# A change to a kernel

A Trainium2 kernel in raw Bass for eight cores. Each change is traced through the code before it is run; then its result is given, and at the end why.

## The reference

~~~python
import math
import jax, jax.numpy as jnp
from jax import lax
import numpy as np
D_MODEL = 1024
BATCH = 4
SEQ = 4096
DEPTH = 2
D_MIX = D_MODEL
N_MIXERS = 4
D_GROUP = D_MIX // N_MIXERS
HEADS_PER_MIXER = 4
HEAD_DIM = D_GROUP // HEADS_PER_MIXER
CHUNK = 128
CONF_KERNEL = 31
POOL_WINDOWS = (2, 4, 8, 16)
SHORT_KERNEL = 3
N_EXPERTS = 16
N_EXPERT_GROUPS = 4
EXPERTS_PER_GROUP = N_EXPERTS // N_EXPERT_GROUPS
TOP_K = 2
D_EXPERT = 512
D_IN_GMLP = 2 * D_GROUP
D_IN_CONF = 2 * D_GROUP
D_IN_POOL = D_GROUP
D_IN_SCONV = 3 * D_GROUP
D_IN = D_IN_GMLP + D_IN_CONF + D_IN_POOL + D_IN_SCONV
ALPHA = (2 * DEPTH) ** 0.25
BETA = (8 * DEPTH) ** -0.25
LN_EPS = 1e-5
RMS_EPS = 1e-6
kernel_name = "hybrid_gmlp_conformer_pool_shortconv_sharedrouter_moe"
def layer_norm(x, g, b):
    xf = x.astype(jnp.float32)
    mu = jnp.mean(xf, -1, keepdims=True)
    var = jnp.mean(jnp.square(xf - mu), -1, keepdims=True)
    y = (xf - mu) * lax.rsqrt(var + LN_EPS)
    return (y * g.astype(jnp.float32) + b.astype(jnp.float32)).astype(x.dtype)
def group_rms_norm(y, g):
    B_, S_, _ = y.shape
    yf = y.astype(jnp.float32).reshape(B_, S_, N_MIXERS, D_GROUP)
    yf = yf * lax.rsqrt(jnp.mean(jnp.square(yf), -1, keepdims=True) + RMS_EPS)
    return (yf.reshape(B_, S_, D_MIX) * g.astype(jnp.float32)).astype(y.dtype)
def causal_depthwise_conv(x, w):
    K, C = w.shape
    return lax.conv_general_dilated(
        x, w[:, None, :].astype(x.dtype), window_strides=(1,),
        padding=[(K - 1, 0)], dimension_numbers=('NWC', 'WIO', 'NWC'),
        feature_group_count=C)
def spatial_gating_mixer(z, ln_g, ln_b, w_s, b_s):
    u, v = jnp.split(z, 2, axis=-1)
    v = layer_norm(v, ln_g, ln_b)
    B_, S_, _ = v.shape
    v = v.reshape(B_, S_ // CHUNK, CHUNK, HEADS_PER_MIXER, HEAD_DIM)
    mask = jnp.tril(jnp.ones((CHUNK, CHUNK), dtype=bool))
    w = jnp.where(mask, w_s, 0).astype(v.dtype)
    s = jnp.einsum('hts,bnshd->bnthd', w, v) + b_s.T[:, :, None].astype(v.dtype)
    return u * s.reshape(B_, S_, D_GROUP)
def conformer_conv_mixer(z, dw_w, dw_b, ln_g, ln_b, pw):
    a, g = jnp.split(z, 2, axis=-1)
    h = a * jax.nn.sigmoid(g)
    h = causal_depthwise_conv(h, dw_w) + dw_b.astype(h.dtype)
    h = jax.nn.silu(layer_norm(h, ln_g, ln_b))
    return h @ pw
def multiscale_pool_mixer(z, w_grp, scale):
    B_, S_, _ = z.shape
    G = len(POOL_WINDOWS)
    zg = z.astype(jnp.float32).reshape(B_, S_, G, HEAD_DIM)
    csum = jnp.pad(jnp.cumsum(zg, axis=1), ((0, 0), (1, 0), (0, 0), (0, 0)))
    windows = jnp.array(POOL_WINDOWS, dtype=jnp.int32)
    t = jnp.arange(S_, dtype=jnp.int32)[:, None]
    lo_idx = jnp.maximum(t + 1 - windows, 0)
    window_sum = csum[:, 1:] - csum[:, lo_idx, jnp.arange(G)]
    count = jnp.minimum(t + 1, windows).astype(jnp.float32)
    pooled = (window_sum / count[None, :, :, None] - zg).astype(z.dtype)
    y = jnp.einsum('bsgd,gde->bsge', pooled, w_grp).reshape(B_, S_, D_GROUP)
    return y * scale
def short_gated_conv_mixer(z, conv_w):
    b_gate, c_gate, h = jnp.split(z, 3, axis=-1)
    return b_gate * causal_depthwise_conv(c_gate * h, conv_w)
def hybrid_mixer(x, w_in, gm_ln_g, gm_ln_b, gm_w_s, gm_b_s, cf_dw_w, cf_dw_b,
                 cf_ln_g, cf_ln_b, cf_pw, pool_w, pool_scale, sc_w, mix_norm_g, w_o):
    z = x @ w_in
    o1 = D_IN_GMLP
    o2 = o1 + D_IN_CONF
    o3 = o2 + D_IN_POOL
    z_a, z_b, z_c, z_d = z[..., :o1], z[..., o1:o2], z[..., o2:o3], z[..., o3:]
    y = jnp.concatenate([
        spatial_gating_mixer(z_a, gm_ln_g, gm_ln_b, gm_w_s, gm_b_s),
        conformer_conv_mixer(z_b, cf_dw_w, cf_dw_b, cf_ln_g, cf_ln_b, cf_pw),
        multiscale_pool_mixer(z_c, pool_w, pool_scale),
        short_gated_conv_mixer(z_d, sc_w),
    ], axis=-1)
    return group_rms_norm(y, mix_norm_g) @ w_o
def grouped_moe(x, router_w, router_b, w_gate, w_up, w_down):
    B_, S_, D = x.shape
    xt = x.reshape(-1, D)
    logits = (xt @ router_w).astype(jnp.float32)
    sel = logits + router_b.astype(jnp.float32)
    grp = sel.reshape(-1, N_EXPERT_GROUPS, EXPERTS_PER_GROUP)
    grp_score = lax.top_k(grp, TOP_K)[0].sum(-1)
    best = jnp.argmax(grp_score, axis=-1)
    in_group = (jnp.arange(N_EXPERTS) // EXPERTS_PER_GROUP)[None, :] == best[:, None]
    masked = jnp.where(in_group, sel, -jnp.inf)
    _, idx = lax.top_k(masked, TOP_K)
    gates = jax.nn.softmax(jnp.take_along_axis(logits, idx, axis=-1), axis=-1)
    dense_gates = (jax.nn.one_hot(idx, N_EXPERTS, dtype=jnp.float32) * gates[..., None]).sum(1)
    y = jnp.zeros(xt.shape, jnp.float32)
    for e in range(N_EXPERTS):
        h = jax.nn.silu(xt @ w_gate[e]) * (xt @ w_up[e])
        y = y + dense_gates[:, e:e + 1] * (h @ w_down[e]).astype(jnp.float32)
    return y.astype(x.dtype).reshape(B_, S_, D)
def setup_inputs(seed: int = 0) -> dict:
    key = jax.random.key(seed)
    ks = jax.random.split(key, 24)
    L = DEPTH
    def nrm(k, shape, scale):
        return jax.random.normal(k, shape, jnp.float32) * scale
    return {
        "x": nrm(ks[0], (BATCH, SEQ, D_MODEL), 1.0),
        "w_in": nrm(ks[1], (L, D_MODEL, D_IN), D_MODEL ** -0.5),
        "gm_ln_g": 1.0 + nrm(ks[2], (L, D_GROUP), 0.02),
        "gm_ln_b": nrm(ks[3], (L, D_GROUP), 0.02),
        "gm_w_s": nrm(ks[4], (L, HEADS_PER_MIXER, CHUNK, CHUNK), CHUNK ** -0.5),
        "gm_b_s": 1.0 + nrm(ks[5], (L, HEADS_PER_MIXER, CHUNK), 0.02),
        "cf_dw_w": nrm(ks[6], (L, CONF_KERNEL, D_GROUP), CONF_KERNEL ** -0.5),
        "cf_dw_b": nrm(ks[7], (L, D_GROUP), 0.02),
        "cf_ln_g": 1.0 + nrm(ks[8], (L, D_GROUP), 0.02),
        "cf_ln_b": nrm(ks[9], (L, D_GROUP), 0.02),
        "cf_pw": nrm(ks[10], (L, D_GROUP, D_GROUP), D_GROUP ** -0.5),
        "pool_w": nrm(ks[11], (L, len(POOL_WINDOWS), HEAD_DIM, HEAD_DIM), HEAD_DIM ** -0.5),
        "pool_scale": 1.0 + nrm(ks[12], (L, D_GROUP), 0.02),
        "sc_w": nrm(ks[13], (L, SHORT_KERNEL, D_GROUP), SHORT_KERNEL ** -0.5),
        "mix_norm_g": 1.0 + nrm(ks[14], (L, D_MIX), 0.02),
        "w_o": nrm(ks[15], (L, D_MIX, D_MODEL), BETA * D_MIX ** -0.5),
        "ln1_g": 1.0 + nrm(ks[16], (L, D_MODEL), 0.02),
        "ln1_b": nrm(ks[17], (L, D_MODEL), 0.02),
        "router_w": nrm(ks[18], (D_MODEL, N_EXPERTS), D_MODEL ** -0.5),
        "router_b": nrm(ks[19], (N_EXPERTS,), 0.01),
        "exp_w_gate": nrm(ks[20], (L, N_EXPERTS, D_MODEL, D_EXPERT), D_MODEL ** -0.5),
        "exp_w_up": nrm(ks[21], (L, N_EXPERTS, D_MODEL, D_EXPERT), D_MODEL ** -0.5),
        "exp_w_down": nrm(ks[22], (L, N_EXPERTS, D_EXPERT, D_MODEL), BETA * D_EXPERT ** -0.5),
        "ln2_g": 1.0 + nrm(ks[23], (L, D_MODEL), 0.02),
        "ln2_b": nrm(jax.random.fold_in(ks[23], 1), (L, D_MODEL), 0.02),
    }
def reference(x, w_in, gm_ln_g, gm_ln_b, gm_w_s, gm_b_s, cf_dw_w, cf_dw_b, cf_ln_g,
              cf_ln_b, cf_pw, pool_w, pool_scale, sc_w, mix_norm_g, w_o, ln1_g, ln1_b,
              router_w, router_b, exp_w_gate, exp_w_up, exp_w_down, ln2_g, ln2_b):
    for l in range(DEPTH):
        m = hybrid_mixer(x, w_in[l], gm_ln_g[l], gm_ln_b[l], gm_w_s[l], gm_b_s[l],
                         cf_dw_w[l], cf_dw_b[l], cf_ln_g[l], cf_ln_b[l], cf_pw[l],
                         pool_w[l], pool_scale[l], sc_w[l], mix_norm_g[l], w_o[l])
        x = layer_norm(ALPHA * x + m, ln1_g[l], ln1_b[l])
        f = grouped_moe(x, router_w, router_b, exp_w_gate[l], exp_w_up[l], exp_w_down[l])
        x = layer_norm(ALPHA * x + f, ln2_g[l], ln2_b[l])
    return x
~~~

## The kernel

This version passes the check below. Parts that the changes do not touch are left out, as marked.

~~~python
from contextlib import ExitStack
import numpy as np
import concourse.bass as bass
import concourse.mybir as mybir
from concourse.bass_utils import run_bass_kernel_spmd
F32 = mybir.dt.float32
BF16 = mybir.dt.bfloat16
I32 = mybir.dt.int32
ALU = mybir.AluOpType
AF = mybir.ActivationFunctionType
AX = mybir.AxisListType
_DSZ = {F32: 4, BF16: 2, I32: 4}
L = 2
D = 1024
NCORES = 8
SEQ = 4096
TM = 2048
HALO = 128
T = TM + HALO
NT = T // 128
NE = 16
DE = 512
ALPHA = float((2 * L) ** 0.25)
LN_EPS = 1e-5
RMS_EPS = 1e-6
NB = 512
XNB = 512
XBLOCKS = [(0, 128)] + [(128 + i * XNB, XNB) for i in range(TM // XNB)]
MBLOCKS = [(0, 128)] + [(128 + i * NB, NB) for i in range(TM // NB)]
XOFF = []
# ... lines 31 to 34 left out
XT_COLS = _o
CAP = 384
CT = CAP // 128
NSLOT = NE * CAP
WING = [(0, 512), (512, 1024), (1024, 1280), (1280, 2048)]
NPP = 86
PP_DW = 0
PP_DWB = 62
PP_CLG = 64
PP_CLB = 66
PP_PSC = 68
PP_SCW = 70
PP_MG = 76
PP_BS = 82
class Ref:
    __slots__ = ("ap", "buf", "box")
    def __init__(self, ap, buf, box):
        self.ap = ap
        self.buf = buf
        self.box = box
    def v(self, fn):
        return Ref(fn(self.ap), self.buf, self.box)
class Buf:
    def __init__(self, handle, name, P, F, dtype):
        self.h = handle
        self.name = name
        self.P = P
        self.F = F
        self.dtype = dtype
        self.esz = _DSZ[dtype]
        self.entries = {}
        self.whole = False
    def __call__(self, f0=0, f1=None, p0=0, p1=None):
        if f1 is None:
            f1 = self.F
        if p1 is None:
            p1 = self.P
        assert 0 <= f0 < f1 <= self.F and 0 <= p0 < p1 <= self.P, (self.name, f0, f1, p0, p1)
        if self.whole:
            return Ref(self.h[p0:p1, f0:f1], self, (0, self.P, 0, self.F * self.esz))
        return Ref(self.h[p0:p1, f0:f1], self, (p0, p1, f0 * self.esz, f1 * self.esz))
class View:
    def __init__(self, buf, f0, dtype, F):
        self.b = buf
        self.off = f0 * buf.esz
        self.esz = _DSZ[dtype]
        self.F = F
        self.ap = buf.h[:, f0:f0 + F * self.esz // buf.esz].bitcast(dtype)
    def __call__(self, f0=0, f1=None, p0=0, p1=128):
        if f1 is None:
            f1 = self.F
        assert 0 <= f0 < f1 <= self.F
        if self.b.whole:
            return Ref(self.ap[p0:p1, f0:f1], self.b, (0, self.b.P, 0, self.b.F * self.b.esz))
        return Ref(self.ap[p0:p1, f0:f1], self.b, (p0, p1, self.off + f0 * self.esz, self.off + f1 * self.esz))
class Dram:
    def __init__(self, ap, name):
        self.ap = ap
        self.name = name
        self.entries = {}
    def rows(self, a, c):
        return Ref(self.ap, self, (0, 1, a, c))
def _ov(a, b):
    return a[0] < b[1] and b[0] < a[1] and a[2] < b[3] and b[2] < a[3]
def _cov(o, i):
    return o[0] <= i[0] and i[1] <= o[1] and o[2] <= i[2] and i[3] <= o[3]
TABLE_SLACK = 25.0
LAT = {"pe": 0.2, "act": 0.06, "dve": 0.06, "pool": 0.1, "sp": 0.05}
def _free(rf):
    n = 1
    for d in rf.ap.shape[1:]:
        n *= d
    return n
def _cost(E, w, r):
    n = max(_free(x) for x in list(w) + list(r)) if E.name != "pe" else _free(w[0])
    if E.name == "pe":
        f = 4.0 if r[0].ap.dtype == F32 else 1.0
        return f * (max(n, 60) / 2150.0 + 0.003)
    if E.name == "act":
        return 0.19 + n * 0.00083
    if E.name == "pool":
        return 0.1 + n * 0.0022
    return 0.1 + n * (0.00104 if len(r) > 1 else 0.0008)
def _bytes(w, r):
    rf = (list(r) + list(w))[0] if not w else w[0]
    n = 128
    for x in (list(w) + list(r)):
        if isinstance(x.buf, Dram):
            continue
        n = 128 * (x.box[3] - x.box[2])
        if x.ap.dtype == BF16:
            n *= 2
        break
    return n
class Op:
    __slots__ = ("E", "fn", "w", "r", "dma", "cost", "lat", "preds", "succs", "npred", "prio", "ready", "fin", "tab")
    def __init__(self, E, fn, w, r, dma, cost, lat, tab=None):
        self.E, self.fn, self.w, self.r, self.dma, self.cost, self.lat, self.tab = E, fn, w, r, dma, cost, lat, tab
# ... lines 133 to 168 left out
def arrange(ops, hop=0.12, dma_gbs=270.0):
    _link(ops)
    N = len(ops)
# ... lines 172 to 254 left out
    def __init__(self, name, eng):
        self.name = name
        self.e = eng
        self.sem = name
        self.ticket = 0
        self.seen = {}
# ... lines 261 to 276 left out
    def flush(self):
        ops, self.prog = self.prog, None
        order, starts, span = arrange(ops)
        self.spans.append(span)
        self.plan.append([(ops[n], starts[n]) for n in order])
        for n in order:
            o = ops[n]
            if o.dma is not None:
                self._dma(o.E, o.fn, o.dma[0], o.w, o.r, o.dma[2])
            else:
                self.op(o.E, o.fn, o.w, o.r)
# ... lines 288 to 303 left out
    def _waits(self, E, need):
        for sk, val in need.items():
            if E.seen.get(sk, 0) >= val:
                continue
            E.e.wait_ge(self.sems[sk], val)
            E.seen[sk] = val
            self.n_wait += 1
    def _record(self, reads, writes, sk, val):
        for wr in writes:
            ent = wr.buf.entries
            wb = wr.box
            dead = [k for k in ent if _cov(wb, k[0])]
            for k in dead:
                del ent[k]
            ent[(wb, sk, True)] = val
        for r in reads:
            r.buf.entries[(r.box, sk, False)] = val
    def replay(self, rec):
        rec()
    def op(self, E, fn, w=(), r=(), tab=None):
        if self.rec is not None:
            self.rec.append(lambda: self.op(E, fn, w, r, tab))
            return None
        if self.prog is not None:
            self.prog.append(Op(E, fn, tuple(w), tuple(r), None, _cost(E, w, r), LAT[E.name], tab))
            return None
        self._waits(E, self._collect(E, r, w, False))
        ins = fn(E.e)
        E.ticket += 1
        ins.then_inc(self.sems[E.sem], 1)
        self._record(r, w, E.sem, E.ticket)
        self.n_inst += 1
        return ins
    def dma(self, E, out, in_, semkey, w=(), r=(), group_left=0):
        self._dma(E, lambda e: e.dma_start(out=out, in_=in_), semkey, w, r, group_left)
    def scatter(self, out, idx, in_, semkey, w=(), r=(), group_left=0):
        self._dma(self.pool, lambda e: e.indirect_dma_start(
            out=out, out_offset=bass.IndirectOffsetOnAxis(ap=idx, axis=0), in_=in_, in_offset=None),
            semkey, w, r, group_left)
    def gather(self, out, in_, idx, semkey, w=(), r=(), group_left=0):
        self._dma(self.pool, lambda e: e.indirect_dma_start(
            out=out, out_offset=None, in_=in_, in_offset=bass.IndirectOffsetOnAxis(ap=idx, axis=0)),
            semkey, w, r, group_left)
    def branch_in(self, tag, bufs):
        engs = [self.pe, self.act, self.dve, self.pool, self.sp]
        saved = [(E.sem, E.ticket, dict(E.seen)) for E in engs], [(b, dict(b.entries)) for b in bufs]
        for E in engs:
            E.sem = E.name + tag
            E.ticket = 0
        return saved
# ... lines 354 to 382 left out
def build(n_layers=L, stop=None):
    nc = bass.Bass("TRN2", target_bir_lowering=False, dynamic_dma_scratch_size=8192)
    def din(name, shape):
        return nc.dram_tensor(name, list(shape), F32, kind="ExternalInput").ap()
    x_d = din("x", [T, D])
# ... lines 388 to 408 left out
    out_d = nc.dram_tensor("out", [TM, D], F32, kind="ExternalOutput").ap()
    xgD = Dram(nc.dram_tensor("xg", [NSLOT + 2 * T, D], BF16, kind="Internal").ap(), "xg")
    ygD = [Dram(nc.dram_tensor("yg%d" % l, [NSLOT, D], F32, kind="Internal").ap(), "yg%d" % l) for l in range(L)]
    with ExitStack() as st:
        allbufs = [xgD] + ygD
        def sb(name, F, dt=F32, P=128):
            h = st.enter_context(nc.sbuf_tensor("s_" + name, [P, F], dt))
            bf = Buf(h, name, P, F, dt)
            allbufs.append(bf)
            return bf
        def ps(name, F, dt=F32):
            h = st.enter_context(nc.psum_tensor(name, [128, F], dt))
            bf = Buf(h, name, 128, F, dt)
            bf.whole = True
            allbufs.append(bf)
            return bf
# ... lines 425 to 432 left out
        sems = {k: st.enter_context(nc.semaphore(k)) for k in semnames}
        em = Emitter(nc, sems)
        em.prog = []
        PE, ACT, DVE, POOL, SP = em.pe, em.act, em.dve, em.pool, em.sp
        xtok = sb("xtok", NT * D)
        xT = sb("xT", XT_COLS, BF16)
        wbuf = sb("wbuf", 24576, BF16)
        lnp = sb("lnp", 2048)
        bc3 = sb("bc3", 768)
# ... lines 442 to 457 left out
        SW = NB + 32
        NS = 9
        ZL0, CH0, TM0 = 0, 2, 4
        scr = sb("scr", NS * SW)
        scrb = sb("scrb", 5632, BF16)
        HBW = 30 + NB + 2
        hbb = sb("hbb", 2 * HBW, BF16)
        dg = sb("dg", 4 * 128, BF16)
        sm = sb("sm", 328)
        def SG(k, nb):
            return scr(k * SW, k * SW + nb)
        xbs = [(lambda a=0, c=D, k=k: scrb(1536 + k * D + a, 1536 + k * D + c)) for k in range(4)]
        rb = sb("rb", 10 * 64)
        gov = sb("gov", NT * NE)
        geff = sb("geff", 2 * NT)
        gai = sb("gai", 2 * NT, I32)
        sci = sb("sci", 2 * NT, I32)
        trash = sb("trash", 2 * NT)
        ebase = sb("ebase", NE)
        mka = sb("mka", 144, BF16)
# ... lines 478 to 484 left out
        def wmS(a=0, c=512):
            return scr(7 * SW + a, 7 * SW + c)
        ACC = [lambda a, c, p0=0, p1=128, k=k: scr((7 + k) * SW + a, (7 + k) * SW + c, p0, p1) for k in range(2)]
        def S(i, f0=0, f1=SW, p0=0, p1=128):
            return scr(i * SW + f0, i * SW + f1, p0, p1)
        B = [ps("pb%d" % i, 512) for i in range(6)]
        pTs = [ps("pT%d" % i, 1024, BF16) for i in range(2)]
        rbank = View(pTs[0], 0, F32, 512)
        def mm(out, lhsT, rhs, start, stop):
            em.op(PE, lambda e: e.matmul(out.ap, lhsT.ap, rhs.ap, start=start, stop=stop), w=[out], r=[lhsT, rhs])
        def act(out, in_, func, bias=None, scale=None, extra_r=()):
            kw = {}
            if bias is not None:
                kw["bias"] = bias.ap if isinstance(bias, Ref) else bias
            if scale is not None:
                kw["scale"] = scale.ap if isinstance(scale, Ref) else scale
            rr = [in_] + [a for a in (bias, scale) if isinstance(a, Ref)] + list(extra_r)
            em.op(ACT, lambda e: e.activation(out=out.ap, in_=in_.ap, func=func, **kw), w=[out], r=rr,
                  tab={AF.Ln: "ln", AF.Exp: "ln", AF.Silu: "silu", AF.Tanh: "silu"}.get(func))
        def tt(E, out, a, b, op):
            em.op(E, lambda e: e.tensor_tensor(out=out.ap, in0=a.ap, in1=b.ap, op=op), w=[out], r=[a, b])
        def ts(E, out, a, s1, op0, s2=None, op1=None):
            rr = [a] + [s for s in (s1, s2) if isinstance(s, Ref)]
            a1 = s1.ap if isinstance(s1, Ref) else s1
            a2 = s2.ap if isinstance(s2, Ref) else s2
            if op1 is None:
                em.op(E, lambda e: e.tensor_scalar(out=out.ap, in0=a.ap, scalar1=a1, scalar2=None, op0=op0), w=[out], r=rr)
            else:
                em.op(E, lambda e: e.tensor_scalar(out=out.ap, in0=a.ap, scalar1=a1, scalar2=a2, op0=op0, op1=op1),
                      w=[out], r=rr)
        def stt(E, out, a, s, b, op0, op1):
            rr = [a, b] + ([s] if isinstance(s, Ref) else [])
            sv = s.ap if isinstance(s, Ref) else s
            em.op(E, lambda e: e.scalar_tensor_tensor(out=out.ap, in0=a.ap, scalar=sv, in1=b.ap, op0=op0, op1=op1),
                  w=[out], r=rr)
        def zero(rf):
            em.op(DVE, lambda e: e.memset(rf.ap, 0.0), w=[rf])
        def cpy(E, out, in_):
            if E is ACT:
                em.op(E, lambda e: e.copy(out=out.ap, in_=in_.ap), w=[out], r=[in_])
            else:
                em.op(E, lambda e: e.tensor_copy(out=out.ap, in_=in_.ap), w=[out], r=[in_])
        def powm(out, in_, n):
            act(out, in_, AF.Ln)
            act(out, out, AF.Exp, scale=-0.5)
        def xloc(t0):
            if t0 < 128:
                return 0, t0
            return 1 + (t0 - 128) // XNB, (t0 - 128) % XNB
        def xT_tok(t0, n, kc):
            xb_, c0 = xloc(t0)
            nbx = XBLOCKS[xb_][1]
            assert c0 + n <= nbx
            return xT(XOFF[xb_] + kc * nbx + c0, XOFF[xb_] + kc * nbx + c0 + n)
        def xtile(i, f0=0, f1=D):
            return xtok(i * D + f0, i * D + f1)
        def pipeline(items, stages):
            n, m = len(items), len(stages)
            for step in range(n + m - 1):
                for k in range(m - 1, -1, -1):
                    idx = step - k
                    if 0 <= idx < n:
                        stages[k](idx, items[idx])
        def SMT(i, a, c):
            return sm(i * 17 + a, i * 17 + c)
        def ln_stages(goff, ring0=0):
            def sA(r, i):
                for c in range(2):
                    em.op(DVE, lambda e, c=c: e.bn_stats(out=SMT(i, c * 6, c * 6 + 6).ap, in_=xtile(i, c * 512, (c + 1) * 512).ap),
                          w=[SMT(i, c * 6, c * 6 + 6)], r=[xtile(i, c * 512, (c + 1) * 512)])
                em.op(DVE, lambda e: e.bn_aggr(out=SMT(i, 12, 14).ap, in_=SMT(i, 0, 12).ap), w=[SMT(i, 12, 14)],
                      r=[SMT(i, 0, 12)])
                ts(DVE, SMT(i, 14, 15), SMT(i, 13, 14), LN_EPS, ALU.add)
            def sB(r, i):
                powm(SMT(i, 15, 16), SMT(i, 14, 15), 1)
                stt(DVE, SMT(i, 16, 17), SMT(i, 12, 13), -1.0, SMT(i, 15, 16), ALU.mult, ALU.mult)
            def sC(r, i):
                act(xtile(i), xtile(i), AF.Identity, bias=SMT(i, 16, 17), scale=SMT(i, 15, 16))
            def sD(r, i):
                tt(POOL, xtile(i), xtile(i), lnp(goff, goff + D), ALU.mult)
                tt(POOL, xtile(i), xtile(i), lnp(goff + D, goff + 2 * D), ALU.add)
            return [sA, sB, sC, sD]
        def xT_stages(scale0=None, alpha_after=False, pt_fixed=None):
            def sE(r, i):
                xb = xbs[r % 4]
                if scale0 is not None and i == 0:
                    act(xb(), xtile(i), AF.Identity, scale=scale0)
                elif alpha_after:
                    act(xb(), xtile(i), AF.Identity, scale=1.0 / ALPHA)
                else:
                    cpy(ACT, xb(), xtile(i))
            def sF(r, i):
                xb = xbs[r % 4]
                pT = pTs[r % 2 if pt_fixed is None else pt_fixed]
                for kc in range(8):
                    em.op(PE, lambda e, kc=kc: e.transpose(out=pT(kc * 128, (kc + 1) * 128).ap, in_=xb(kc * 128, (kc + 1) * 128).ap,
                                                    identity=identb().ap),
                          w=[pT(kc * 128, (kc + 1) * 128)], r=[xb(kc * 128, (kc + 1) * 128), identb()])
            def sG(r, i):
                pT = pTs[r % 2 if pt_fixed is None else pt_fixed]
                b, c0 = xloc(i * 128)
                nb = XBLOCKS[b][1]
                dst = xT(XOFF[b], XOFF[b] + 8 * nb).v(
                    lambda ap: ap.rearrange("p (k t) -> p k t", k=8)[:, :, c0:c0 + 128])
                src = pT().v(lambda ap: ap.rearrange("p (k t) -> p k t", k=8))
                cpy(ACT, dst, src)
            return [sE, sF, sG]
        def rms_group(yf, nb, gcol, c0):
            sq = S(TM0 + 2, 0, nb)
            for j in range(2):
                act(sq, yf[j], AF.Square)
                mm(B[4](0, nb), ones(), sq, j == 0, j == 1)
            ve = S(TM0 + 1, 0, nb)
            ts(DVE, ve, B[4](0, nb), 1.0 / 256.0, ALU.mult, RMS_EPS, ALU.add)
            powm(ve, ve, nb)
            for j in range(2):
                stt(DVE, yT((c0 + j) * nb, (c0 + j + 1) * nb), yf[j], ppb(gcol + j, gcol + j + 1), ve, ALU.mult, ALU.mult)
        cl = [(identf, ident_d), (maskT, maskT_d), (rcfix, rcfix_d), (invw, invw_d), (hflag, hflag_d), (vmask, vmask_d), (rbb, rbb_d),
              (ebase, ebase_d), (trash, trash_d)]
        for n, (bf, d) in enumerate(cl):
            em.dma(SP, bf().ap, d, "dc", w=[bf()], group_left=len(cl) - 1 - n)
        for b, (t0, nb) in enumerate(MBLOCKS):
            for i in range(t0 // 128, (t0 + nb) // 128):
                em.dma(SP, xtile(i).ap, x_d[i * 128:(i + 1) * 128, :], "dx%d" % b, w=[xtile(i)],
                       group_left=(t0 + nb) // 128 - 1 - i)
        em.dma(POOL, rwb().ap.rearrange("p (k n) -> p k n", k=8), rw_d.rearrange("(k p) n -> p k n", p=128), "dcp",
               w=[rwb()])
        cpy(ACT, identb(), identf())
        em.op(DVE, lambda e: e.memset(ones().ap, 1.0), w=[ones()])
        em.op(DVE, lambda e: e.memset(onesb().ap, 1.0), w=[onesb()])
        tt(DVE, trib(), maskT(), identf(), ALU.subtract)
        em.op(DVE, lambda e: e.memset(scrb(0, D).ap, 0.0), w=[scrb(0, D)])
        em.dma(SP, xgD.ap[0:NSLOT, :].rearrange("(j p) d -> p j d", p=128),
               scrb(0, D).ap.rearrange("p (o d) -> p o d", o=1).to_broadcast([128, NSLOT // 128, D]), "dz",
               w=[xgD.rows(0, 1000)], r=[scrb(0, D), xtile(NT - 1)])
        def load_layer_weights(l):
            for q, (c0, c1) in enumerate(WING):
                em.dma(POOL, wbuf(c0 * 8, c1 * 8).ap.rearrange("p (k n) -> p k n", k=8),
                       w_in_d[l, :, c0:c1].rearrange("(k p) n -> p k n", p=128), "dwin%d" % q,
                       w=[wbuf(c0 * 8, c1 * 8)])
            for q in range(2):
                em.dma(POOL, wbuf(16384 + q * 4096, 16384 + (q + 1) * 4096).ap.rearrange("p (k n) -> p k n", k=4),
                       w_o_d[l, q * 512:(q + 1) * 512, :].rearrange("(k p) n -> p k n", p=128), "dwo",
                       w=[wbuf(16384 + q * 4096, 16384 + (q + 1) * 4096)], group_left=1 - q)
        def load_layer_params(l):
            lst = [(SP, ppb(), pp_d[l]), (SP, bc3(), bc3_d[l]), (SP, lnp(), lnp_d[l, :, 0:2048]), (SP, wmS(), gmwT_d[l])]
            n = len(lst)
            for k, (E, rf, d) in enumerate(lst):
                em.dma(E, rf.ap, d, "dpar", w=[rf], group_left=n - 1 - k)
            em.dma(POOL, pwb().ap.rearrange("p (k n) -> p k n", k=2),
                   cf_pw_d[l].rearrange("(k p) n -> p k n", p=128), "dparp", w=[pwb()], group_left=1)
            em.dma(POOL, pbd().ap.rearrange("p (k n) -> p k n", k=2),
                   pbd_d[l].rearrange("(k p) n -> p k n", p=128), "dparp", w=[pbd()], group_left=0)
            ts(DVE, lnp(), lnp(), ALPHA, ALU.mult)
            tt(DVE, wmT().v(lambda ap: ap.rearrange("p (h t) -> p h t", h=4)),
               wmS().v(lambda ap: ap.rearrange("p (h t) -> p h t", h=4)),
               maskT().v(lambda ap: ap.rearrange("p (o t) -> p o t", o=1).to_broadcast([128, 4, 128])), ALU.mult)
        def load_expert(l, e, tag=""):
            s = e % 2
            base = s * 12288
            em.dma(POOL, wbuf(base, base + 4096).ap.rearrange("p (k n) -> p k n", k=8),
                   wg_d[l, e].rearrange("(k p) n -> p k n", p=128), "dwg%d%s" % (s, tag), w=[wbuf(base, base + 4096)])
            em.dma(POOL, wbuf(base + 4096, base + 8192).ap.rearrange("p (k n) -> p k n", k=8),
                   wu_d[l, e].rearrange("(k p) n -> p k n", p=128), "dwu%d%s" % (s, tag), w=[wbuf(base + 4096, base + 8192)])
            em.dma(POOL, wbuf(base + 8192, base + 12288).ap.rearrange("p (k n) -> p k n", k=4),
                   wd_d[l, e].rearrange("(k p) n -> p k n", p=128), "dwd%d%s" % (s, tag), w=[wbuf(base + 8192, base + 12288)])
        load_layer_weights(0)
        load_layer_params(0)
        pipeline(list(range(NT)), xT_stages())
        def win(kc, c0, c1):
            for (g0_, g1_) in WING:
                if g0_ <= c0 and c1 <= g1_:
                    o = g0_ * 8 + kc * (g1_ - g0_) - g0_
                    return wbuf(o + c0, o + c1)
        def wo(kc, c0, c1):
            return wbuf(16384 + kc * 1024 + c0, 16384 + kc * 1024 + c1)
        zrot = [0]
        dgi = [0]
        pre_e0 = [False]
        def zbank():
            b = B[2 + zrot[0] % 2]
            zrot[0] += 1
            return b
        def zmm(bank, t0, nb, col0):
            for kc in range(8):
                mm(bank(0, nb), win(kc, col0, col0 + 128), xT_tok(t0, nb, kc), kc == 0, kc == 7)
        def finish_dump():
            for i in range(1, NT):
                em.dma(SP, out_d[(i - 1) * 128:i * 128, :], xtile(i).ap, "dout", r=[xtile(i)])
            SP.e.wait_ge(sems["dout"], em.dma_count["dout"])
            build.stats = (em.n_inst, em.n_wait)
        if stop == "setup":
            finish_dump()
            return nc
        for l in range(n_layers):
            for j in range(2):
                zero(hbb(j * HBW, j * HBW + 30))
                zero(S(ZL0 + j, 0, 15))
                zero(S(CH0 + j, 0, 2))
            last = (l == n_layers - 1)
            def G_section(b):
                t0, nb = MBLOCKS[b]
                tiles = list(range(t0 // 128, (t0 + nb) // 128))
                state_only = last and b == 0 and stop is None
                GS = 292
                def g_bufs(r):
                    p = r % 2
                    p = 0
                    pUV, pS_ = B[0], B[1]
                    sl = [(lambda a, c: gtmp(a, c)), (lambda a, c: gtmp(256 + a, 256 + c)), (lambda a, c: gtmp(a, c))]
                    u_sb, vn, yg = sl[0](0, 256), sl[1](0, 256), sl[2](0, 256)
                    q = lambda a, c: sm(GS + a, GS + c)
                    vb = lambda a, c: scrb(1024 + a, 1024 + c)
                    return pUV, pS_, sl, u_sb, vn, yg, q, vb, pTs[1]
                def g0(r, i):
                    pUV = g_bufs(r)[0]
                    for kc in range(8):
                        mm(pUV(), xT_tok(i * 128, 128, kc), win(kc, 0, 512), kc == 0, kc == 7)
                def g1(r, i):
                    pUV, pS_, sl, u_sb, vn, yg, q, vb, pT = g_bufs(r)
                    cpy(ACT, u_sb, pUV(0, 256))
                    cpy(ACT, vn, pUV(256, 512))
                def g2(r, i):
                    pUV, pS_, sl, u_sb, vn, yg, q, vb, pT = g_bufs(r)
                    em.op(DVE, lambda e: e.bn_stats(out=q(0, 6).ap, in_=vn.ap), w=[q(0, 6)], r=[vn])
                    em.op(DVE, lambda e: e.bn_aggr(out=q(6, 8).ap, in_=q(0, 6).ap), w=[q(6, 8)], r=[q(0, 6)])
                    ts(DVE, q(8, 9), q(7, 8), LN_EPS, ALU.add)
                def g3(r, i):
                    pUV, pS_, sl, u_sb, vn, yg, q, vb, pT = g_bufs(r)
                    powm(q(9, 10), q(8, 9), 1)
                def g4(r, i):
                    pUV, pS_, sl, u_sb, vn, yg, q, vb, pT = g_bufs(r)
                    ts(DVE, vn, vn, q(6, 7), ALU.subtract, q(9, 10), ALU.mult)
                    tt(DVE, vn, vn, bc3(0, 256), ALU.mult)
                    tt(DVE, vb(0, 256), vn, bc3(256, 512), ALU.add)
                def g5(r, i):
                    pUV, pS_, sl, u_sb, vn, yg, q, vb, pT = g_bufs(r)
                    for h in range(4):
                        mm(pS_(64 * h, 64 * h + 64), wmT(128 * h, 128 * h + 128), vb(64 * h, 64 * h + 64), True, True)
                def g6(r, i):
                    pUV, pS_, sl, u_sb, vn, yg, q, vb, pT = g_bufs(r)
                    for h in range(4):
                        stt(DVE, sl[2](64 * h, 64 * h + 64), pS_(64 * h, 64 * h + 64), ppb(PP_BS + h, PP_BS + h + 1),
                            sl[0](64 * h, 64 * h + 64), ALU.add, ALU.mult)
                    em.op(DVE, lambda e: e.bn_stats(out=q(10, 16).ap, in_=yg.ap), w=[q(10, 16)], r=[yg])
                    em.op(DVE, lambda e: e.bn_aggr(out=q(16, 18).ap, in_=q(10, 16).ap), w=[q(16, 18)], r=[q(10, 16)])
                    stt(DVE, q(18, 19), q(16, 17), q(16, 17), q(17, 18), ALU.mult, ALU.add)
                    ts(DVE, q(18, 19), q(18, 19), RMS_EPS, ALU.add)
                def g7(r, i):
                    pUV, pS_, sl, u_sb, vn, yg, q, vb, pT = g_bufs(r)
                    powm(q(19, 20), q(18, 19), 1)
                    stt(DVE, vb(256, 512), yg, q(19, 20), bc3(512, 768), ALU.mult, ALU.mult)
                def g8(r, i):
                    pUV, pS_, sl, u_sb, vn, yg, q, vb, pT = g_bufs(r)
                    for c in range(2):
                        em.op(PE, lambda e, c=c: e.transpose(out=pT(c * 128, (c + 1) * 128).ap,
                                                        in_=vb(256 + c * 128, 256 + (c + 1) * 128).ap,
                                                        identity=identb().ap),
                              w=[pT(c * 128, (c + 1) * 128)], r=[vb(256 + c * 128, 256 + (c + 1) * 128), identb()])
                def g9(r, i):
                    pT = g_bufs(r)[8]
                    c0 = i * 128 - t0
                    dst = yT(0, 2 * nb).v(lambda ap: ap.rearrange("p (k t) -> p k t", k=2)[:, :, c0:c0 + 128])
                    cpy(ACT, dst, pT(0, 256).v(lambda ap: ap.rearrange("p (k t) -> p k t", k=2)))
# ... lines 749 to 751 left out
            def CPS_section(b):
                t0, nb = MBLOCKS[b]
                tiles = list(range(t0 // 128, (t0 + nb) // 128))
                state_only = last and b == 0 and stop is None
                accs = []
                for j in range(2):
# ... lines 758 to 769 left out
                else:
                    pcs = [zbank(), zbank()]
                    for k in range(31):
                        for j in range(2):
# ... lines 774 to 776 left out
                            GE = (POOL, ACT, POOL, ACT)[slot]
# ... lines 778 to 817 left out
                for j in range(2):
                    tt(DVE, accs[j], accs[j], mean, ALU.subtract)
                    tt(DVE, accs[j], accs[j], ve, ALU.mult)
                    act(scrb(j * nb, (j + 1) * nb), accs[j], AF.Silu, bias=ppb(PP_CLB + j, PP_CLB + j + 1),
                        scale=ppb(PP_CLG + j, PP_CLG + j + 1))
                yf = []
# ... lines 824 to 865 left out
                def zmm_to(bank, col0):
                    zmm(bank, t0, nb, col0)
                    return bank
# ... lines 869 to 891 left out
            def O0_section(b):
                t0, nb = MBLOCKS[b]
                tiles = list(range(t0 // 128, (t0 + nb) // 128))
                for r, i in enumerate(tiles):
                    c0 = i * 128 - t0
                    banks = (B[0], B[1]) if r % 2 == 0 else (B[2], B[3])
                    for nh in range(2):
                        for kc in range(8):
                            mm(banks[nh](), yT(kc * nb + c0, kc * nb + c0 + 128), wo(kc, nh * 512, (nh + 1) * 512),
                               kc == 0, kc == 7)
                        stt(DVE, xtile(i, nh * 512, (nh + 1) * 512), xtile(i, nh * 512, (nh + 1) * 512), ALPHA, banks[nh](),
                            ALU.mult, ALU.add)
            def A_section(b):
                t0, nb = MBLOCKS[b]
                tiles = list(range(t0 // 128, (t0 + nb) // 128))
                pipeline(tiles, ln_stages(0) + xT_stages(alpha_after=True, pt_fixed=0))
            def R_section(b):
                t0, nb = MBLOCKS[b]
                i0, nt = t0 // 128, nb // 128
                n = nt * NE
# ... lines 912 to 927 left out
                v16 = lambda rf: rf.v(lambda ap: ap.rearrange("p (t e) -> p t e", e=NE))
                b16 = lambda rf: rf.v(lambda ap: ap.rearrange("p (t o) -> p t o", o=1).to_broadcast([128, nt, NE]))
                e16 = lambda rf: rf.v(lambda ap: ap.rearrange("p (o e) -> p o e", o=1).to_broadcast([128, nt, NE]))
                def rmax(out, in_, f):
                    em.op(DVE, lambda e: e.reduce_max(out=out.ap, in_=in_.ap.rearrange("p (a f) -> p a f", f=f), axis=AX.X),
                          w=[out], r=[in_])
                def rsum(out, in_):
                    em.op(DVE, lambda e: e.reduce_sum(out=out.ap, in_=in_.ap.rearrange("p (a f) -> p a f", f=NE), axis=AX.X),
                          w=[out], r=[in_])
# ... lines 937 to 945 left out
                tt(DVE, ing.v(lambda ap: ap.rearrange("p (t g) -> p t g", g=4)),
                   gs.v(lambda ap: ap.rearrange("p (t g) -> p t g", g=4)),
                   gmax.v(lambda ap: ap.rearrange("p (t o) -> p t o", o=1).to_broadcast([128, nt, 4])), ALU.is_equal)
                ts(DVE, ing, ing, 1.0, ALU.subtract, 1e30, ALU.mult)
                tt(DVE, v4(msk), v4(sel),
                   ing.v(lambda ap: ap.rearrange("p (g o) -> p g o", o=1).to_broadcast([128, nt * 4, 4])), ALU.add)
                rmax(m1, msk, NE)
                tt(DVE, v16(eq1), v16(msk), b16(m1), ALU.is_equal)
# ... lines 954 to 996 left out
                tt(DVE, gov(i0 * NE, (i0 + nt) * NE), eq1, eq2, ALU.add)
                for t in range(nt):
                    for k in range(2):
                        c = k * NT + i0 + t
                        m = c
                        em.scatter(xgD.ap, sci(c, c + 1).ap, xbs[t]().ap, "dsc", w=[xgD.rows(m, m + 1)],
                                   r=[xbs[t](), sci(c, c + 1)], group_left=2 * nt - 1 - (2 * t + k))
                if b == len(MBLOCKS) - 1:
                    mm(col(128, NE), onesb(), cum, True, True)
                    rmax(m1.v(lambda ap: ap[:, 0:1]), col(128, NE), NE)
                    ts(DVE, flag(), m1.v(lambda ap: ap[:, 0:1]), float(CAP), ALU.is_gt)
            def recorded(fn, *a):
                em.rec = []
                fn(*a)
                r_, em.rec = em.rec, None
                return r_
            def interleave(ra, rb):
                na, nb_ = len(ra), len(rb)
                out, ia, ib = [], 0, 0
                while ia < na or ib < nb_:
                    if ib >= nb_ or (ia < na and ia * nb_ <= ib * na):
                        out.append(ra[ia]); ia += 1
                    else:
                        out.append(rb[ib]); ib += 1
                return out
            nblk = len(MBLOCKS)
            skip0 = last and stop is None
            if skip0:
                CPS_section(0)
            fb = 1 if skip0 else 0
            G_section(fb)
            CPS_section(fb)
            O0_section(fb)
            em.op(DVE, lambda e: e.memset(mka(128, 144).ap, 0.0), w=[mka(128, 144)])
            for b in range(fb, nblk):
                ra = recorded(A_section, b) + recorded(R_section, b)
                if b + 1 < nblk:
                    x = interleave(ra, recorded(G_section, b + 1))
                    for rec in interleave(x, recorded(CPS_section, b + 1)):
                        em.replay(rec)
                    O0_section(b + 1)
                    pass
                else:
                    for rec in ra:
                        em.replay(rec)
            if stop == "mixer":
                finish_dump()
                return nc
            em.dma(SP, lnp().ap, lnp_d[l, :, 2048:4096], "dln2", w=[lnp()])
            load_expert(l, 0)
            load_expert(l, 1)
            yg = ygD[l]
            def x_load(e):
                s = e % 2
                em.dma(SP, xgS[s](0, CT * D).ap.rearrange("p (j d) -> p j d", j=CT),
                       xgD.ap[e * CAP:(e + 1) * CAP, :].rearrange("(j p) d -> p j d", p=128), "dxg%d" % s,
                       w=[xgS[s](0, CT * D)], r=[xgD.rows(0, 1000)])
            def x_turn(e, j):
                s = e % 2
                pT = pTs[j % 2]
                for kc in range(8):
                    src = xgS[s](j * D + kc * 128, j * D + (kc + 1) * 128)
                    dst = pT(kc * 128, (kc + 1) * 128)
                    em.op(PE, lambda e_, src=src, dst=dst: e_.transpose(out=dst.ap, in_=src.ap, identity=identb().ap),
                          w=[dst], r=[src, identb()])
                dst = xgT[s](0, CT * D).v(
                    lambda ap: ap.rearrange("p (k t) -> p k t", k=8)[:, :, j * 128:(j + 1) * 128])
                cpy(ACT, dst, pT().v(lambda ap: ap.rearrange("p (k t) -> p k t", k=8)))
            x_load(0)
            x_load(1)
            for j in range(CT):
                x_turn(0, j)
            yi = 0
            for e_ in range(NE):
# ... lines 1071 to 1073 left out
                for fc in range(4):
                    pG = B[(fc % 2) * 2]
                    pU = B[(fc % 2) * 2 + 1]
                    for (pX, w0) in ((pG, base), (pU, base + 4096)):
                        for kc in range(8):
                            mm(pX(0, CAP), wbuf(w0 + kc * 512 + fc * 128, w0 + kc * 512 + (fc + 1) * 128),
                               xgT[s](kc * CAP, (kc + 1) * CAP), kc == 0, kc == 7)
                    sg = SG(fc % 2, CAP)
                    act(sg, pG(0, CAP), AF.Silu)
                    tt(DVE, scrb(hb0 + fc * CAP, hb0 + (fc + 1) * CAP), sg, pU(0, CAP), ALU.mult)
                    if e_ + 1 < NE and fc >= 1:
                        x_turn(e_ + 1, fc - 1)
                if e_ + 2 < NE:
                    x_load(e_ + 2)
                for j in range(CT):
                    yb = ybs[yi % 4]
                    for nh in range(2):
                        pY = B[4 + nh]
                        for fc in range(4):
                            mm(pY(), scrb(hb0 + fc * CAP + j * 128, hb0 + fc * CAP + (j + 1) * 128),
                               wbuf(base + 8192 + fc * 1024 + nh * 512, base + 8192 + fc * 1024 + (nh + 1) * 512),
                               fc == 0, fc == 3)
                        cpy(DVE, yb(nh * 512, (nh + 1) * 512), pY())
                    r0 = e_ * CAP + j * 128
                    em.dma(SP, yg.ap[r0:r0 + 128, :], yb().ap, "dy%d" % (yi % 4), w=[yg.rows(r0, r0 + 128)], r=[yb()])
                    yi += 1
                if e_ + 2 < NE:
                    load_expert(l, e_ + 2)
            em.flush()
            for E in (PE, ACT, DVE, POOL, SP):
                em._waits(E, em._collect(E, [flag(0, 1, 0, 1)], [], True))
            over = nc.values_load(flag(0, 1, 0, 1).ap, min_val=0, max_val=1,
                                  skip_runtime_bounds_check_because="the comparison that writes it gives 0 or 1")
            tag = "_f%d" % l
            with nc.If(over != 0):
                saved = em.branch_in(tag, allbufs)
                tl = list(range(1 if last else 0, NT))
                pipeline(tl, xT_stages(alpha_after=True))
                load_expert(l, 0, tag)
                load_expert(l, 1, tag)
                it = 0
                for e_ in range(NE):
                    base = (e_ % 2) * 12288
                    for b, (t0, nb) in enumerate(XBLOCKS):
                        if last and b == 0:
                            continue
                        hb0 = (it % 2) * 4 * XNB
                        for fc in range(4):
                            pG = B[(fc % 2) * 2]
                            pU = B[(fc % 2) * 2 + 1]
                            for (pX, w0) in ((pG, base), (pU, base + 4096)):
                                for kc in range(8):
                                    mm(pX(0, nb), wbuf(w0 + kc * 512 + fc * 128, w0 + kc * 512 + (fc + 1) * 128),
                                       xT_tok(t0, nb, kc), kc == 0, kc == 7)
                            sg = SG(fc % 2, nb)
                            act(sg, pG(0, nb), AF.Silu)
                            tt(DVE, scrb(hb0 + fc * nb, hb0 + (fc + 1) * nb), sg, pU(0, nb), ALU.mult)
                        for i in range(t0 // 128, (t0 + nb) // 128):
                            c0 = i * 128 - t0
                            for nh in range(2):
                                pY = B[4 + nh]
                                for fc in range(4):
                                    mm(pY(), scrb(hb0 + fc * nb + c0, hb0 + fc * nb + c0 + 128),
                                       wbuf(base + 8192 + fc * 1024 + nh * 512, base + 8192 + fc * 1024 + (nh + 1) * 512),
                                       fc == 0, fc == 3)
                                stt(DVE, xtile(i, nh * 512, (nh + 1) * 512), pY(), gov(i * NE + e_, i * NE + e_ + 1),
                                    xtile(i, nh * 512, (nh + 1) * 512), ALU.mult, ALU.add)
                        it += 1
                    if e_ + 2 < NE:
# ... lines 1143 to 1148 left out
            def c_gather(r, i):
                for k in range(2):
                    q = (r % 3) * 2 + k
                    c = k * NT + i
                    em.gather(ygs[q]().ap, yg.ap, gai(c, c + 1).ap, "dg%d" % q, w=[ygs[q]()],
                              r=[yg.rows(0, NSLOT), gai(c, c + 1)])
            def c_add(r, i):
                for k in range(2):
                    q = (r % 3) * 2 + k
                    c = k * NT + i
                    stt(DVE, xtile(i), ygs[q](), geff(c, c + 1), xtile(i), ALU.mult, ALU.add)
            def c_out(r, i):
                em.dma(SP, out_d[(i - 1) * 128:i * 128, :], xtile(i).ap, "dout", r=[xtile(i)])
            def c_scale(r, i):
                tt(POOL, xtile(i), xtile(i), lnp(0, D), ALU.mult)
                tt(DVE, xtile(i), xtile(i), lnp(D, 2 * D), ALU.add)
            stages = [c_gather, lambda r, i: None, c_add] + ln_stages(0)[:3] + [c_scale]
            if last:
                pipeline(list(range(1, NT)), stages + [c_out])
            else:
                pipeline(list(range(NT)), stages + xT_stages(scale0=hflag()))
                load_layer_params(l + 1)
        em.flush()
        SP.e.wait_ge(sems["dout"], em.dma_count["dout"])
        build.stats = (em.n_inst, em.n_wait)
        build.em = em
    return nc
_CACHE = {}
# ... lines 1177 to 1261 left out
~~~

## The check

Each version is built for the chip and then run in the instruction-level simulator with its race detector on. The run must end, and the outputs must be finite and agree with the reference within bounds. A version can fail by a data race, a semaphore race, a deadlock, NaN or inf, wrong values, a read of memory that it has not written, or a refusal by the build. The simulator fills memory that was never written with NaN and refuses most reads of bytes that still belong to an earlier tile. The race detector takes semaphore waits and drains, with what follows from them, as order. Queue order serves between TensorE's matmuls and transposes, except in the row-tile case below; on another engine it does not order a compute instruction's write after an earlier compute instruction's read, whatever the distance. It also counts as data races, when nothing orders them, two engines on one PSUM bank and 32-partition quadrant, reads included; two matmuls from different row tiles of one tiling mode into one bank and quadrant; and two Pool instructions in which different Q7 cores both read or both write the same 16 partitions, the cores being counted from each operand's start partition. A wait on an engine's compute instruction covers its earlier compute instructions. Most reads of SBUF or PSUM bytes last written under another tensor's name are refused, padding included.

## Change 1, to the kernel above

~~~diff
--- before.py
+++ after.py
@@ -650,7 +650,11 @@
                    wd_d[l, e].rearrange("(k p) n -> p k n", p=128), "dwd%d%s" % (s, tag), w=[wbuf(base + 8192, base + 12288)])
         load_layer_weights(0)
         load_layer_params(0)
-        pipeline(list(range(NT)), xT_stages())
+        def X_section(b):
+            t0, nb = MBLOCKS[b]
+            pipeline(list(range(t0 // 128, (t0 + nb) // 128)), xT_stages(pt_fixed=1))
+        X_section(0)
+        X_section(1)
         def win(kc, c0, c1):
             for (g0_, g1_) in WING:
                 if g0_ <= c0 and c1 <= g1_:
@@ -1030,6 +1034,8 @@
             em.op(DVE, lambda e: e.memset(mka(128, 144).ap, 0.0), w=[mka(128, 144)])
             for b in range(fb, nblk):
                 ra = recorded(A_section, b) + recorded(R_section, b)
+                if l == 0 and b + 2 < nblk:
+                    ra = interleave(ra, recorded(X_section, b + 2))
                 if b + 1 < nblk:
                     x = interleave(ra, recorded(G_section, b + 1))
                     for rec in interleave(x, recorded(CPS_section, b + 1)):
~~~

### Trace

1. Hunks in order.
   - Hunk 1: the prologue's `pipeline(list(range(NT)), xT_stages())` becomes `X_section(b)`, called for blocks 0 and 1. It uses `xT_stages(pt_fixed=1)`: `xtile`, `xbs[r % 4]` (in `scrb`), `pTs[1]`, `xT`.
   - Hunk 2: for `l == 0` and `b + 2 < nblk`, the recording of `X_section(b + 2)` is interleaved into `ra`, the A and R recordings of block b.

2. Are all blocks still transposed before use? `MBLOCKS` has 5 entries: (0,128), then 128, 640, 1152 and 1664 with 512 tokens each. The prologue covers 0 and 1. Trips b=0, 1, 2 add 2, 3, 4; trips 3 and 4 add none. `G_section(b+1)` and `CPS_section(b+1)` at trip b read `xT` of block b+1, which an earlier trip or the prologue filled. `XBLOCKS` has the same bounds, so `xloc` sends each tile to its own region. Coverage holds.

3. Is `xtile` still the raw input when X reads it? `O0_section(b+2)` is the first writer of those tiles and comes at the end of trip b+1. X of b+2 is replayed in trip b. This closes.

4. Who else uses `xbs`? `xbs[k]` is `scrb(1536 + k*1024, ...)`, four buffers spanning 1536 to 5632. G uses `scrb` 1024 to 1536, and the printed CPS activation uses 0 to 1024. A's `sE` writes `xbs[r % 4]`. R later scatters `xbs[t]().ap` into `xgD.ap` for t in range(nt). So in blocks of four tiles all four buffers carry A's normalized tokens from `sE` until the scatters near the end of R. X's `sE` now writes the same `xbs[r % 4]` during that span.

5. Do the positions really cross? Take trip b=1. A for 4 tiles records 4+3+1+2+1+8+1 = 20 operations per tile, 80 in all. By the pipeline order A's `sE` sits at indices 29, 44, 57, 69. X records 4*(1+8+1) = 40, with `sE` at 0, 9, 19, 29 and the last operation at 39. `interleave` spreads proportionally, so with N operations in A+R, X's fourth `sE` lands near 29/40 of N. R is partly left out; its printed part alone includes several vector operations and 8 scatters. Once R has more than about 16 operations, N exceeds 96 and 0.725*N passes 69. X then overwrites `xbs[3]` after A filled it. The scatters are R's last records in this trip (the final `if b == len(MBLOCKS) - 1` is not taken), so that write comes ahead of them. With R at the 100 or so operations its routing work suggests, X's third write falls near 0.475*180 = 85, past A's 57 as well.

6. Does a tracked dependency save the contents? `replay` calls the record, and `em.op` appends it to `prog` with its `w` and `r`. The scheduler's body is left out, but the dependencies have only this program order as their source. The order A `sE`, X `sE`, scatter is therefore kept, with waits between. That makes it no race: the scatter reads a properly ordered but wrong value, a raw `x` tile of block 2, and puts it in `xg` rows assigned to block 1's tokens.

7. Does the reverse crossing happen too? At b=0, A has one tile and its `sE` is at index 10 of its list. X's `sE(0)` is at 0 and its eight transposes are at 1 to 8. With N near 80 the ratio is 2, so A's `sE` falls near X index 5. X's remaining transposes of `xbs[0]` then read block 0's normalized tile and place it in `xT` of block 2. The exact index depends on left-out operations of R; the kind of fault is the same.

8. What about `pTs[1]`? G's `g8` transposes into `pT(0, 256)` of `pTs[1]`, and `g9` copies it out. X's `sF` writes `pTs[1]` 0 to 1024, and the second interleave merges X with G. An X transpose recorded between `g8` and `g9` replaces G's result. The buffer is `whole`, so both users are ordered by the tracker, again without a race. `rbank` is on `pTs[0]` and is not touched by X.

9. Could the result be harmless, or NaN? The expert phase reads `xgD` through `x_load`, so wrong rows become wrong expert outputs, which `c_add` adds into `xtile`. The overflow branch recomputes only when `over` is set from counts above `CAP`. All `xbs` bytes were written, and raw `x` values are finite. Engines and operand shapes are those of `xT_stages`, and no semaphore name is new.

10. Weighing: the overwritten `xbs` before R's scatter is met in program order on any schedule, given an R of ordinary length. The `pTs[1]` sharing adds to it. Both are ordered and finite. The forecast is wrong values, through expert inputs that belong to other tokens.

Verdict before the run: it gives wrong values (chance of passing: 4 in 100).

### Result

The version gave wrong values.

~~~text
output 0 (4, 4096, 1024): relative error 3.396e-01 (under 2e-2 is asked for); farthest at (0, 1771, 510): 2.7675588130950928 for -0.08166712522506714
~~~

## Trying a fix

Steps 4 to 8 found it: `xbs` and `pTs[1]` are shared at crossed positions. In output 0's 3.396e-01, token 1771 likely lies in tile 14, block 4, whose X runs in trip 2; steps 7 and 8 fit its 2.7675588130950928 for -0.08166712522506714.

~~~diff
--- before.py
+++ after.py
@@ -653,5 +653,5 @@
         def X_section(b):
             t0, nb = MBLOCKS[b]
-            pipeline(list(range(t0 // 128, (t0 + nb) // 128)), xT_stages(pt_fixed=1))
+            pipeline(list(range(t0 // 128, (t0 + nb) // 128)), xT_stages(pt_fixed=0))
         X_section(0)
         X_section(1)
@@ -1036,5 +1036,5 @@
                 ra = recorded(A_section, b) + recorded(R_section, b)
                 if l == 0 and b + 2 < nblk:
-                    ra = interleave(ra, recorded(X_section, b + 2))
+                    ra = ra + recorded(X_section, b + 2)
                 if b + 1 < nblk:
                     x = interleave(ra, recorded(G_section, b + 1))
~~~

X now follows R's scatters in `ra`, and `interleave` keeps that order, so `xbs` passes from one owner to the next. With `pt_fixed=0` X shares only `pTs[0]`, which A and likely R's `rbank` use earlier in the same list; `g8` and `g9` keep `pTs[1]`. The 40 added records shift A and R against G and CPS. The remaining risk is a left-out CPS line using `pTs[0]` or `xbs`, but A already ran beside it. Chance of passing: 90 in 100.

The patched version passed the check.

The run confirms the two lines together; neither was tested alone, and the patched version was not run on a chip. The patch cures the fault: X is recorded after A and R, so `xbs` changes owner once its readers are recorded, and `g8` and `g9` keep `pTs[1]`. It gives up the mixing of X with A and R; the prologue's second PSUM buffer was already given up by change 1, whose X used `pTs[1]` alone. The try's "steps 7 and 8 fit" is right for step 7 only: step 8 describes damage to G's result, which in trips 0 to 2 belongs to blocks 1 to 3, not to block 4. That R's `rbank` is used in that list, and that CPS avoids these buffers, are guesses at left-out lines.

## Why change 1 failed

The deciding rule comes from the code: `_record` and `_waits` order overlapping accesses in the order in which `flush` issues them (the links that `arrange` keeps are in left-out lines). They do not keep a buffer reserved from its write to its intended read. Before the change, the whole transpose pipeline was recorded ahead of every A, R and G section, which protected `xbs` and `pTs[1]`. A chip would execute the same program order and compute the same kind of wrong data (not run).

The trace in hindsight. The forecast was right. Steps 4 to 6 decided it: one `xbs` set, two interleaved writers and a late scatter. Recounting confirms 80 A records, `sE` at 29, 44, 57, 69, and X's 40 with `sE` at 0, 9, 19, 29. Step 6 is false in "a raw `x` tile of block 2": its trip is b=1, so `X_section(b + 2)` supplies block 3. Steps 5 and 7 lean on R's left-out length ("100 or so operations", "N near 80"), and step 8 on the left-out order in which G's stages are recorded. Step 8 is also too broad in "An X transpose": only the transposes with `kc` 0 and 1 write columns 0 to 256 of `pTs[1]`, where G's result lies. The result settles that some corruption occurs with finite values. The place of the largest error, if the left-out host code maps the rows as `TM` suggests, fits step 7, or the reverse of step 8, which step 8 missed: `g8` can overwrite columns 0 to 256 of `pTs[1]` between X's transposes and X's `sG`, and so damage `xT` of block b+2. It does not fit the scatter route of steps 5 and 6, since X is interleaved only in trips 0 to 2, whose scatters carry blocks 0 to 2. The crossed use of `xbs` and the sharing of `pTs[1]` are both gone from the patched version, so its pass does not tell them apart.

To carry over. When a recorded section is interleaved with others, check each shared scratch buffer and PSUM bank for a foreign write between its write and its last intended read; tracked dependencies order such a write but do not prevent it.
